# A change to a kernel

A Trainium2 kernel in raw Bass. Each change is traced through the code before it is run; then its result is given, and at the end why.

## The inputs

From the reference program:

~~~python
D_MODEL = 1024
BATCH = 1
SEQ = 1024
DEPTH = 2
DEC_BATCH = 8
DEC_SEQ = 4
PAST_LEN = 1024
PAGE_SIZE = 128
MIX_WIDTH = D_MODEL
M_HEADS = 4
M_DV = (MIX_WIDTH // 2) // M_HEADS
M_DK = M_DV // 2
M_WIDTH = M_HEADS * M_DV
M_CHUNK = 64
GATE_CAP = 15.0
A_HEADS = 4
A_NOPE = 128
A_ROPE = 64
A_DV = (MIX_WIDTH - M_WIDTH) // A_HEADS
A_WIDTH = A_HEADS * A_DV
Q_RANK = 384
KV_RANK = 256
LAT_DIM = KV_RANK + A_ROPE
ROPE_THETA = 10000.0
Q_BLOCK = 128
D_FF = 2816
CONV_W = 3
PLE_DIM = 256
EPS = 1e-6
IN_SIZES = (M_HEADS * M_DK, M_HEADS * M_DK, M_WIDTH, M_WIDTH, M_HEADS, M_HEADS, Q_RANK, KV_RANK, A_ROPE)
kernel_name = 'hymba_mlstm_mla_convffn_step'
~~~

The reference program's inputs, by name, type and shape:

~~~text
x_prompt: float32 [1, 1024, 1024]
x_sample: float32 [8, 4, 1024]
p_prompt: float32 [2, 1, 1024, 256]
p_sample: float32 [2, 8, 4, 256]
cache_mla: float32 [2, 80, 128, 320]
state_mlstm_C: float32 [2, 8, 4, 64, 128]
state_mlstm_n: float32 [2, 8, 4, 64]
state_mlstm_m: float32 [2, 8, 4]
state_ffn_conv: float32 [2, 8, 2, 5632]
page_table: int32 [8, 8]
norm_mix: float32 [2, 1024]
w_in: float32 [2, 1024, 2248]
m_gate_bias: float32 [2, 2, 4]
m_norm: float32 [2, 4, 128]
mla_q_norm: float32 [2, 384]
mla_w_uq: float32 [2, 384, 768]
mla_kv_norm: float32 [2, 256]
mla_w_uk: float32 [2, 256, 4, 128]
mla_w_uv: float32 [2, 256, 4, 128]
w_out: float32 [2, 1024, 1024]
norm_ffn: float32 [2, 1024]
ffn_w_up: float32 [2, 1024, 5632]
ffn_conv: float32 [2, 3, 5632]
ffn_conv_b: float32 [2, 5632]
ffn_w_down: float32 [2, 2816, 1024]
ple_norm: float32 [2, 1024]
ple_w_gate: float32 [2, 1024, 1024]
ple_w_proj: float32 [2, 256, 1024]
final_norm: float32 [1024]
~~~

## The kernel

This version passes the check below. Parts that the changes do not touch are left out, as marked.

~~~python
import contextlib
import math
from contextlib import ExitStack
import numpy as np
import concourse.bass as bass
from concourse import mybir
F32 = mybir.dt.float32
F32R = mybir.dt.float32r
I32 = mybir.dt.int32
ALU = mybir.AluOpType
ACT = mybir.ActivationFunctionType
AXX = mybir.AxisListType.X
P = 128
D_MODEL, SEQ, DEPTH = 1024, 1024, 2
DEC_BATCH, DEC_SEQ, PAGE, N_PAGES = 8, 4, 128, 8
M_HEADS, M_DK, M_DV = 4, 64, 128
# ... lines 17 to 20 left out
KX = D_MODEL // P
NS = DEC_BATCH * DEC_SEQ
NT = SEQ + NS
NC = 3
CH = NT // NC
TT = SEQ // P + 1
NTP = TT * P
JW = 2048
FT = D_FF // P
# ... lines 30 to 43 left out
V_MIX, V_FFN, V_PLE, V_MN, V_QN, V_KVN, V_GB = 0, 8, 16, 24, 28, 31, 33
V_CW = 35
V_CB = V_CW + 2 * FT * CONV_W
V_N = V_CB + 2 * FT
# ... lines 48 to 52 left out
M_QR = M_CATA + 4 * NT
M_QK = M_QR + 2 * NT
# ... lines 55 to 62 left out
M_CQH = M_SSQ + 4 * TT + 4
# ... lines 64 to 67 left out
X_AT = SLAB - KX * NT
# ... lines 69 to 74 left out
    def at(self, word, name, shape, dt=F32):
        assert word % 8 == 0 and word + math.prod(shape[1:]) <= SLAB, name
        return self.nc.alloc_sbuf_tensor_at(name, shape, dt, offset=self.base + 4 * word)
    def bump(self, word, end=SLAB):
# ... lines 79 to 87 left out
        self.parts = hi, lo
# ... lines 89 to 107 left out
    ph = Phase(nc, names)
# ... lines 109 to 125 left out
class WeightRing:
    def __init__(self, take, ph, name, slots=2, stages=None, width=JW, take_parts=None, stage=None, parts=None,
                 ready=0):
        self.ph = ph
        self.stages = slots if stages is None else stages
        self.stage = take(f"{name}_weight_stage", [P, self.stages, width], F32) if stage is None else stage
        take = take if take_parts is None else take_parts
        self.parts = take(f"{name}_weight_parts", [P, slots, 2, width], F32R) if parts is None else parts
        self.ready = ready
    def load(self, sp, j, src, width, slot=None, half=None, free=None):
        slot = j % self.stages if slot is None else slot
        if free is None:
            free = j >= self.stages + self.ready
        if free:
            sp.wait_ge(self.ph["lo_made"], j - self.stages + 1 - self.ready)
        sp.dma_start(self.stage[:, slot, 0:width], src).then_inc(self.ph["stage_loaded"][slot], 16)
    def hi(self, act, j, width, used=None, slot=None, half=None, dst=None, loaded=True):
        slot = j % 2 if slot is None else slot
        half = j // self.stages if half is None else half
        staged = slot % self.stages
        if loaded:
            act.wait_ge(self.ph["stage_loaded"][staged], (half + 1) * 16)
        if used is not None:
            act.wait_ge(*used)
        dst = self.parts[:, slot] if dst is None else dst
        act.activation(dst[:, 0, 0:width], self.stage[:, staged, 0:width], ACT.Copy).then_inc(self.ph["hi_made"], 1)
    def lo(self, dve, j, width, slot=None, dst=None):
        slot = j % 2 if slot is None else slot
        dve.wait_ge(self.ph["hi_made"], j + 1 - self.ready)
        dst = self.parts[:, slot] if dst is None else dst
        dve.tensor_tensor(dst[:, 1, 0:width], self.stage[:, slot % self.stages, 0:width], dst[:, 0, 0:width].bitcast(F32),
                          ALU.subtract).then_inc(self.ph["lo_made"], 1)
def split_high(act, parts, stage, cols):
    return act.activation(parts[:, 0, cols], stage[:, cols], ACT.Copy)
def split_low(dve, parts, stage, cols):
    return dve.tensor_tensor(parts[:, 1, cols], stage[:, cols], parts[:, 0, cols].bitcast(F32), ALU.subtract)
FIRST_HALF, SECOND_HALF = slice(0, JW // 2), slice(JW // 2, JW)
# ... lines 163 to 197 left out
def chunk(c):
    return slice(c * CH, (c + 1) * CH)
NORM = dict(sum_made=1, rt_made=1, rb_made=1, spread_done=1, spread_made=1, hf_made=1, nhi_made=1, nlo_made=1)
def token_tile(c):
    at = c * P if c < TT - 1 else NT - P
    return slice(at, at + P)
class Norm:
    def __init__(self, take, ph, core, name, source, scaled_to, gain, out=None, bank=0):
        self.ph, self.core, self.source, self.scaled_to = ph, core, source, scaled_to
        self.gain, self.out = gain, out
        self.columns = take(f"{name}_norm_columns", [P, 2, TT])
        self.bank = bank
# ... lines 210 to 221 left out
    def spread(self, pe):
        pe.wait_ge(self.ph["rb_made"], 1)
        for c in range(TT):
            tr = pe.transpose(self.core.psum[:, 1 + c // 4, c % 4 * P:(c % 4 + 1) * P],
                              self.columns[:, 1, c:c + 1].to_broadcast([P, P]), self.core.ident)
            if c % 4 == 3 or c == TT - 1:
                tr.then_inc(self.ph["spread_done"], 1)
# ... lines 229 to 234 left out
    def scale(self, dve, k):
        dve.scalar_tensor_tensor(self.scaled_to(k), self.source(k), self.gain[:, k:k + 1], self.core.norm[:],
                                 ALU.mult, ALU.mult).then_inc(self.ph["hf_made"], 1)
    def high(self, act, k):
        act.wait_ge(self.ph["hf_made"], k + 1)
        act.activation(self.out(0, k), self.scaled_to(k), ACT.Copy).then_inc(self.ph["nhi_made"], 1)
    def low(self, dve, k):
        dve.wait_ge(self.ph["nhi_made"], k + 1)
        dve.tensor_tensor(self.out(1, k), self.scaled_to(k), self.out(0, k).bitcast(F32),
                          ALU.subtract).then_inc(self.ph["nlo_made"], 1)
# ... lines 245 to 247 left out
        self.ph, self.core = ph, core
# ... lines 249 to 265 left out
class ThirdNorm:
    BANK = 7
    def __init__(self, ph, core, columns):
        self.ph, self.core, self.columns = ph, core, columns
# ... lines 270 to 283 left out
    def spread(self, pe, c, n, bank=BANK):
        pe.wait_ge(self.ph["rb_made"], n)
        for i, at in enumerate((0, P, CH - P)):
            tr = pe.transpose(self.core.psum[:, bank, at:at + P],
                              self.columns[:, 1, 3 * c + i:3 * c + i + 1].to_broadcast([P, P]), self.core.ident)
        tr.then_inc(self.ph["spread_done"], 1)
# ... lines 290 to 296 left out
        self.ph, self.core, self.sq = ph, core, sq
# ... lines 298 to 313 left out
class ThirdParts:
    def __init__(self, ph, core, X, scaled, H):
        self.ph, self.core, self.X, self.scaled, self.H = ph, core, X, scaled, H
    def scale(self, dve, c, k, n, made):
# ... lines 318 to 324 left out
    def high(self, act, c, k, n):
        act.wait_ge(self.ph["scaled_made"], n + 1)
        act.activation(self.H(0, k, chunk(c)), self.scaled[n % 2], ACT.Copy).then_inc(self.ph["mix_hi_made"], 1)
    def low(self, dve, c, k, n):
        dve.wait_ge(self.ph["mix_hi_made"], n + 1)
        dve.tensor_tensor(self.H(1, k, chunk(c)), self.scaled[n % 2], self.H(0, k, chunk(c)).bitcast(F32),
                          ALU.subtract).then_inc(self.ph["mix_lo_made"], 1)
# ... lines 332 to 342 left out
        ph, block = st.enter_context(phase(nc, **CHAIN, **RING, x_loaded=NC, constants_loaded=1, others_loaded=1))
        squares = ThirdSquares(ph, core, sq)
        norm = ThirdNorm(ph, core, columns)
        ring = WeightRing(take, ph, "mix_projection", stages=1, stage=mem.mix_stage, parts=mem.mix_parts)
# ... lines 347 to 408 left out
def mix_projection(nc, core, mem, X, columns):
# ... lines 410 to 418 left out
    with ExitStack() as st:
        slab = core.slab
        H = mem.H
        sb = slab.bump(M_CQH, X_AT)
# ... lines 423 to 428 left out
        def view(at, n, pattern=None, rows_=P, **sizes):
# ... lines 430 to 445 left out
        ph, block = st.enter_context(phase(
            nc, **RING, **CHAIN, **PARTS, mm_done=1, bank_free=1, og_stored=2, ones_made=1,
            gates_loaded=1, gate_act=1, gate_dve=1, gate_tr=1, gate_zeroed=1, m_ready=1, m_stored=1, cwc_made=1,
            state_zeroed=1, bcast_done=1, kT_done=1, s_done=1, num_done=1, upd_done=1, kT_made=1,
            dm_made=1, decay_made=1, qa_made=1, sd_made=1, kw_made=1, den_step=1, h_made=1,
            state_made=1, sq_step=1, state_stored=1, lsq_made=1, lsq_added=1, lsum_done=1,
            rt_step=1, rs_made=1, rows_done=1, early_loaded=1, half_hi=1, half_lo=1,
            down_loaded=1, down_summed=1, down_stored=1))
        norm = ThirdNorm(ph, core, columns)
        parts = ThirdParts(ph, core, X, scaled, H)
        ready = 0 if l else 1
        ring = WeightRing(None, ph, "mix_projection", stages=1, stage=mem.mix_stage, parts=mem.mix_parts, ready=ready)
        first_third = 1 if l else 0
        LATE = KX * (2 - first_third)
        ps = core.psum
# ... lines 461 to 684 left out
        def _(act):
# ... lines 686 to 782 left out
            for c in range(NCK):
# ... lines 784 to 789 left out
                if c == NCK - 1:
                    for i, d in enumerate((Q_RANK, KV_RANK)):
                        act.wait_ge(ph["lsum_done"], i + 1)
                        act.activation(mem.rt[:, 0, i, :], ps[:, i, 0:TT], ACT.Sqrt, bias=core.eps,
                                       scale=1.0 / d).then_inc(ph["rt_step"], 1)
                squares(c)
        @block.tensor
        def _(pe):
# ... lines 798 to 823 left out
            def spread(c):
                tok = slice(c * P, (c + 1) * P)
                if c:
                    pe.wait_ge(ph["h_made"], 2 * c)
                for h in range(M_HEADS):
                    for i, base in ((0, 0), (1, 32)):
                        mm = pe.matmul(ps[:, B_D + i, h * P:(h + 1) * P],
                                       core.const[base:base + 4, C_SEL + h * P:C_SEL + (h + 1) * P],
                                       rows[base:base + 4, tok], start=True, stop=True)
                        if h == M_HEADS - 1:
                            mm.then_inc(ph["bcast_done"], 1)
                if c:
                    pe.wait_ge(ph["state_made"], M_HEADS * c)
                for hp in range(2):
                    tr = pe.transpose(ps[:, B_KT, hp * P:(hp + 1) * P], kTM[:, c, hp * P:(hp + 1) * P],
                                      core.ident)
                tr.then_inc(ph["kT_done"], 1)
# ... lines 841 to 850 left out
            def values(c):
# ... lines 852 to 858 left out
                for h in range(M_HEADS):
                    pe.matmul(numerators(h), sd[:, c % 2, h, :], vTM[:, c, h, :], start=h < 2, stop=False,
                              skip_group_check=True)
# ... lines 862 to 915 left out
def mla_prepare(nc, core, mem):
    l = core.l
    at = core.slab.at
# ... lines 919 to 953 left out
    ps = core.psum
    with ExitStack() as st:
        ph, block = st.enter_context(phase(
            nc, **RING, cs_loaded=1, og_loaded=1, ukv_loaded=2, ukv_hi=1, ukv_lo=1,
            rb_done=1, scaled=1,
            ahi_made=1, alo_made=1, mm_done=1, bank_free=1, vt_made=1, rot_done=1, rope_step=1, roped=1,
            lat_stored=1, hrt_made=1, hrs_made=1, hn_made=1, otr_done=1, og_made=1, cat_made=1,
            kT_done=1, kT_made=1, s_done=1, step=1, decay_made=1, num_done=1, kwb_made=1, upd_done=1,
            state_made=1, sq_step=1, state_stored=1))
        ring = WeightRing(core.slab.bump(M_UQ), ph, "mla_queries", width=W, stage=mem.uq)
# ... lines 964 to 1022 left out
        def _(pe):
            def spread():
                for i, base in ((0, 0), (1, 32)):
                    for h in range(M_HEADS):
                        pe.matmul(ps[:, B_A if i else B_ROW, h * NS:(h + 1) * NS],
                                  core.const[base:base + 4, C_SEL + h * P:C_SEL + (h + 1) * P],
                                  rows[base:base + 4, tok], start=True, stop=True)
                for hp in range(2):
                    tr = pe.transpose(ps[:, B_KT, hp * NS:(hp + 1) * NS],
                                      kTM[0:NS, C, hp * P:(hp + 1) * P], core.ident[0:NS, 0:NS])
                tr.then_inc(ph["kT_done"], 1)
# ... lines 1034 to 1156 left out
        def _(dve):
            step = Chain(dve, ph["step"])
            def scale(i):
# ... lines 1160 to 1169 left out
            def low(i):
                src, _, _, hi, lo = tiles[i]
                dve.wait_ge(ph["ahi_made"], i + 1)
                dve.tensor_tensor(lo, src, hi.bitcast(F32), ALU.subtract).then_inc(ph["alo_made"], 1)
# ... lines 1174 to 1270 left out
        def _(act):
# ... lines 1272 to 1281 left out
            def high(i):
                src, _, _, hi, _ = tiles[i]
                act.wait_ge(ph["scaled"], i + 1)
                act.activation(hi, src, ACT.Copy).then_inc(ph["ahi_made"], 1)
# ... lines 1286 to 1301 left out
            for n in range(UQ):
# ... lines 1303 to 1312 left out
                if n == 9:
# ... lines 1314 to 1320 left out
                    act.activation(hrt[:, 0, 4 * C:4 * TT], ssq[:, 4 * C:4 * TT], ACT.Sqrt, bias=core.eps,
                                   scale=1.0 / M_DV).then_inc(ph["hrt_made"], 1)
# ... lines 1323 to 1330 left out
def load_pages(sp, core, b, dst, loaded, keys=True, values=True):
# ... lines 1332 to 1337 left out
def mla_attend(nc, core, ckv, kr, qn, qr, kn, vt, cat, pages, out_stage, out_parts, heads_0):
    l = core.l
    at = core.slab.at
# ... lines 1341 to 1344 left out
    with ExitStack() as st:
# ... lines 1346 to 1360 left out
        ph, block = st.enter_context(phase(
            nc, s_done=1, masked=1, max_step=1, neg_made=1, exp_done=1, rec_step=1, p_made=1, tr_done=1, pt_made=1,
            o_done=1, o_used=1, uk_loaded=1, uv_loaded=1, pages_loaded=4, keys_loaded=4, latents_loaded=4, out_loaded=2, out_hi_made=1, out_lo_made=1, heads_hi_made=1, heads_lo_made=1, zeroed=1, ql_done=1,
            q_made=1, new_done=1, new_made=1, past_done=1, past_made=1, row_step=1, sexp_done=1, str_done=1,
            spt_made=1, so_done=1, so_made=1, oT_done=1, oT_made=1, ha_done=1, ha_made=1))
        ps = core.psum
        bank = ps[:, B_SAMPLE, :]
# ... lines 1368 to 1623 left out
        def _(dve):
# ... lines 1625 to 1652 left out
            def sample(n):
# ... lines 1654 to 1669 left out
                elif s == 8:
                    dve.wait_ge(ph["so_done"], gr + 1)
                    dve.tensor_scalar(o[:], bank[:, 0:VW], smx[:, 3:4], None, ALU.mult).then_inc(ph["so_made"], 1)
# ... lines 1673 to 1676 left out
            for p in range(PAIRS + 1):
# ... lines 1678 to 1683 left out
                if p == PAIRS - 1:
                    dve.wait_ge(ph["out_hi_made"], 1)
                    dve.tensor_tensor(out_parts[:, 1, :], out_stage[:, 0, :], out_parts[:, 0, :].bitcast(F32),
                                      ALU.subtract).then_inc(ph["out_lo_made"], 1)
                if p == PAIRS:
                    for k in range(KX):
                        dve.wait_ge(ph["heads_hi_made"], k + 1)
                        dve.tensor_tensor(heads_0[:, 1, k, :], cat[:, k, 0:CH], heads_0[:, 0, k, :].bitcast(F32),
                                          ALU.subtract).then_inc(ph["heads_lo_made"], 1)
# ... lines 1693 to 1706 left out
F_U = F_G2_B + 2 * JW
F_UROW = (2 * UW + 7) // 8 * 8
# ... lines 1709 to 1714 stand in the diff
    l = core.l
    ORDER = (0, 1, 2, 3), (2, 3, 0, 1), (0, 1, 2, 3)
    JOBS = (0, 1, 2, 3), (2, 3, 4, 5), (4, 5, 6, 7)
    R0 = 8
    B_NORM = 7
    CW = 2 * KX * CH
# ... lines 1721 to 1727 left out
    LAST = FT - 1
    PRODUCTS, ROWS = 7, 4
# ... lines 1730 to 1738 left out
    at = core.slab.at
    with ExitStack() as st:
        B = {}
        for name, half, kh, word in (("b11", 0, 0, F_B11), ("b21", 0, 1, F_B21), ("b22", 1, 1, F_B22),
                                     ("b12", 1, 0, F_B12)):
# ... lines 1744 to 1771 left out
        sb = core.slab.bump(F_T, X_AT)
        hist = sb("conv_history", [P, 2 * FT, DEC_BATCH, CONV_W - 1])
        t = sb("conv_sum", [P, 2, NT])
        tail = sb("conv_tail", [P, 2 * FT, DEC_BATCH + 1, CONV_W - 1])
        t_odd = sb("conv_sum_odd", [P, NT])
# ... lines 1777 to 1782 stand in the diff
        wd_at = [i * 2 * DK * P for i in range(4)] + [F_G2_B]
        wd = [at(word, f"down_units_{i}", [P, 2, DK * P], F32R) for i, word in enumerate(wd_at)]
        wd_raw = [at(word, f"down_units_raw_{i}", [P, 2, DK * P]) for i, word in enumerate(wd_at)]
        ph, block = st.enter_context(phase(
            nc, **RING, **NORM, **SQUARES, embedding_loaded=2, down_sq_made=1, down_sq_used=1,
            x_loaded=NC, x_kept=4, x_back=2, chi_made=1, clo_made=1, proj_done=1, proj_added=1,
            hist_loaded=1, zeroed=1, w_loaded=2, w_summed=1, w_hi_made=1, w_lo_made=1,
# ... lines 1790 to 1796 stand in the diff
        gain = vec[:, V_FFN:V_FFN + KX]
        def samples(row):
# ... lines 1799 to 1819 left out
        def place(half, k, q, a, b):
            return B[half, k // KH][:, q, k % KH:k % KH + 2, a - half * HF:b - half * HF]
# ... lines 1822 to 1827 left out
        def added(n):
            return sum(len(ADDED_TO[i // ROWS]) for i in range(n + 1))
        def pair(r):
            return ps[:, BANKS[2 * r]:BANKS[2 * r] + 2, 0:SUB]
        def right(p, g):
            k0, k1 = X_GROUPS[g]
# ... lines 1834 to 1839 stand in the diff
        def _(sp):
            def load_out(r, w):
                ring.load(sp, r, core.w_out[ds1(l), w].rearrange("l p n -> (l p) n"), JW)
            def keep(i, tiles_, c):
                sp.dma_start(core.x_dram[:, tiles_, chunk(c)], X[:, tiles_, chunk(c)]).then_inc(ph["x_kept"][i], 16)
            def load_up(f):
                slot = slot_of(f)
                src = core.w_up[ds1(l), ds1(f)].rearrange("l f p n -> (l f p) n")
                if f == 1:
                    for cols in (slice(0, 3 * UNIT), slice(3 * UNIT, 4 * UNIT)):
                        sp.dma_start(stage[:, 1, cols], src[:, cols]).then_inc(ph["w_loaded"][slot], 16)
# ... lines 1851 to 1864 left out
            def load_other(p, g):
                k0, k1 = X_GROUPS[g]
                if p > 4:
                    sp.wait_ge(ph["xlo_made"], NG * (p - 1) + g + 1)
# ... lines 1869 to 2002 left out
        def _(act):
# ... lines 2004 to 2021 left out
            def high(c, ks):
                for _, k, half, a, b in third_parts(c):
                    if k in ks:
                        act.wait_ge(ph["hf_made"], KX * c + k + 2)
                        act.activation(place(half, k, 0, a, b), X[:, k:k + 2, a:b], ACT.Copy)\
                           .then_inc(ph["nhi_made"], 1)
# ... lines 2028 to 2037 left out
            def taps(f, q):
# ... lines 2039 to 2047 left out
                act.activation(tokens(to[:, SEQ:NT]), samples(row)[:, :, CONV_W - 1:], ACT.Identity, bias=bias,
                               scale=w2).then_inc(ph["taps_ready"], 1)
# ... lines 2050 to 2082 left out
            def right_high(p, g):
                k0, k1 = X_GROUPS[g]
                if p in SUMMED:
                    act.wait_ge(ph["right_summed"], NG * SUMMED[p] + g + 1)
                else:
                    act.wait_ge(ph["right_loaded"][NG * (p % 2) + g], 16 * (p // 2 + 1))
                act.activation(xb[p % 2][:, k0:k1, 0, :], right(p, g), ACT.Copy).then_inc(ph["xhi_made"], 1)
# ... lines 2090 to 2193 left out
            for f in range(3, FT):
# ... lines 2195 to 2210 left out
                if f == LAST:
                    right_high(0, 4)
# ... lines 2213 to 2227 stand in the diff
                    down_high(n + 2)
                if p + 1 < PRODUCTS and r < 3:
                    right_high(p + 1, 2 * r)
# ... lines 2231 to 2236 stand in the diff
                for k in ks:
                    dve.wait_ge(ph["chi_made"], KX * (c - 1) + k + 1)
                    dve.tensor_tensor(heads[c][:, 1, k, :], cat[:, k, chunk(c)], heads[c][:, 0, k, :].bitcast(F32),
                                      ALU.subtract).then_inc(ph["clo_made"], 1)
# ... lines 2241 to 2259 left out
            def scale(c, k):
# ... lines 2261 to 2265 left out
            def low(c, ks):
                for n, k, half, a, b in third_parts(c):
                    if k in ks:
                        dve.wait_ge(ph["nhi_made"], n + 1)
                        dve.tensor_tensor(place(half, k, 1, a, b), X[:, k:k + 2, a:b],
                                          place(half, k, 0, a, b).bitcast(F32), ALU.subtract)\
                           .then_inc(ph["nlo_made"], 1)
# ... lines 2273 to 2373 left out
            def right_low(p, g):
                k0, k1 = X_GROUPS[g]
                dve.wait_ge(ph["xhi_made"], NG * p + g + 1)
                dve.tensor_tensor(xb[p % 2][:, k0:k1, 1, :], right(p, g), xb[p % 2][:, k0:k1, 0, :].bitcast(F32),
                                  ALU.subtract).then_inc(ph["xlo_made"], 1)
# ... lines 2379 to 2397 left out
            def add_end_square(i):
                half, m = SQUARED[i][0], kept_square(i)
                dve.wait_ge(ph["down_sq_made"], i + 1)
                if m:
                    dve.wait_ge(ph["down_sq_used"], m)
                row = core.norm[:, half_cols(half)]
                dve.tensor_tensor(row, row, end_sq[:, m % 2, :], ALU.add).then_inc(ph["down_sq_used"], 1)
# ... lines 2405 to 2513 left out
            for f in range(3, FT):
# ... lines 2515 to 2538 left out
                if f == LAST:
                    right_low(0, 2)
                c12(f, 0)
                if f == LAST:
                    down_low(1)
# ... lines 2544 to 2560 stand in the diff
                    add_down(i)
                if 2 <= n < UNITS - 2:
                    down_low(n + 2)
                if p + 1 < PRODUCTS and r < 3:
                    if p + 1 in SUMMED:
                        right_sum(p + 1, 2 * r)
                        right_sum(p + 1, 2 * r + 1)
                    right_low(p + 1, 2 * r)
# ... lines 2569 to 2576 stand in the diff
            def project(s):
                c, w, r, i = sets[s]
                if r:
                    pe.wait_ge(ph["lo_made"], r)
# ... lines 2581 to 2589 left out
            def sums(c, added):
                pe.wait_ge(ph["sq_used"], added)
# ... lines 2592 to 2597 left out
                mm.then_inc(ph["sum_made"], 1)
            def spread(c):
                pe.wait_ge(ph["rb_made"], c + 1)
                for i, n in enumerate((0, P, CH - P)):
                    tr = pe.transpose(ps[:, B_NORM, n:n + P],
                                      columns[:, 1, 3 * c + i:3 * c + i + 1].to_broadcast([P, P]), core.ident)
                tr.then_inc(ph["spread_done"], 1)
# ... lines 2605 to 2627 left out
            def product(f, i, s, a, x, begin):
                at, out = slice(s * SUB, (s + 1) * SUB), bank(i, s)
                for k in range(KH):
                    w = [unit(slot_of(f), a, q, k) for q in range(2)]
                    parts = [part[:, k, at] for part in x]
# ... lines 2633 to 2681 left out
            def down(n):
# ... lines 2683 to 2685 left out
                else:
                    pe.wait_ge(ph[("c11_made", "u2_made", "c21_made", "c12_made")[r]], 2 * LAST)
                pe.wait_ge(ph["wd_lo_made"], n + 1)
                w, fresh = wd[down_slot(n)], p % 2 == 0
                for s in range(2):
                    out, cols = bank(r, s), slice(s * SUB, (s + 1) * SUB)
                    for k in range(DK):
                        if r == 0 and s == 0 and k % 2 == 0:
                            pe.wait_ge(ph["xlo_made"], NG * p + k // 2 + 1)
                        high, low = [w[:, q, k * P:(k + 1) * P] for q in range(2)]
# ... lines 2696 to 2699 left out
                mm.then_inc(ph["unit_done"], 1)
# ... lines 2701 to 2712 left out
            pe.wait_ge(ph["lo_made"], R0)
# ... lines 2714 to 2719 left out
def layer_embedding(nc, core, mem, X, stage, columns, final):
    l = core.l
    last = l == DEPTH - 1
    at = core.slab.at
    CW = 2 * KX * CH
    PC = 4 * CH
    S = NC * KX
    sets = [(c, THIRDS[c][i // 2], THIRD_JOBS[c][i // 2], i) for c in range(NC) for i in range(KX)]
    with ExitStack() as st:
        E = [at(word, f"e_chunk_{c}", [P, 2, KX, CH], F32R) for c, word in enumerate((0, CW, M_QK))]
        sb = core.slab.bump(M_QK + CW, X_AT - 2 * JW)
        wp = sb("proj_parts", [P, 2, JW], F32R)
        p_at = M_QR, M_QK + CW + 2 * JW, M_QK + CW + 2 * JW + PC
        pp = [at(word, f"p_parts_{c}", [P, 2, 2, CH], F32R) for c, word in enumerate(p_at)]
        pf = [at(word + 2 * CH, f"p_in_{c}", [P, 2, CH]) for c, word in enumerate(p_at)]
        sb = core.slab.bump(M_QK + CW + 2 * JW + 2 * PC, X_AT - 2 * JW)
        row = sb("inverse_row", [P, NT])
        sg = sb("gate_sigmoid", [P, 2, CH])
        sq = sb("embedding_squares", [P, 2, CH])
        scaled = [at(2 * CW, "mix_scaled_0", [P, CH])[:], sb("mix_scaled_1", [P, CH])[:]]
# ... lines 2740 to 2747 stand in the diff
        ps = core.psum
        def gain(k):
            return core.vec[:, V_PLE + k:V_PLE + k + 1]
# ... lines 2751 to 2753 left out
        def place(q):
            return wp if q == 1 else ring.parts[:, 0 if q == 0 else (q - 1) % 2]
        USED = {3: 2, 4: 4, 5: 10, 6: 12, 7: 18, 8: 20}
        @block.sync
        def _(sp):
# ... lines 2759 to 2763 left out
            def store(c, tiles_):
                out, done = (core.y_out, ph["y_stored"][c]) if last else (core.x_dram, ph["x_stored"][c])
                sp.dma_start(out[:, tiles_, chunk(c)], X[:, tiles_, chunk(c)]).then_inc(done, 16)
# ... lines 2767 to 2772 left out
            if not last:
                sp.wait_ge(ph["x_made"], KX)
                store(0, slice(0, KX))
                sp.dma_start(mem.mix_stage[:, 0, :], core.w_in[ds1(l + 1), 0].rearrange("l p n -> (l p) n"))\
                  .then_inc(ph["mix_loaded"], 16)
# ... lines 2778 to 2784 stand in the diff
                for c in range(2):
                    sp.wait_ge(ph["y_made"], KX * (c + 1))
                    store(c, slice(0, KX))
                for i in range(0, KX, 2):
                    sp.wait_ge(ph["y_made"], 2 * KX + i + 2)
                    store(2, slice(i, i + 2))
                for c in range(2):
                    sp.wait_ge(ph["y_stored"][c], 16)
                sp.wait_ge(ph["y_stored"][2], 16 * KX // 2)
            else:
                sp.wait_ge(ph["x_made"], 2 * KX)
                store(1, slice(0, KX))
                for i in range(0, KX, 2):
                    sp.wait_ge(ph["x_made"], 2 * KX + i + 2)
# ... lines 2799 to 2805 left out
        def _(act):
            def high(c, ks):
                for k in ks:
                    act.activation(E[c][:, 0, k, :], X[:, k, chunk(c)], ACT.Copy, scale=gain(k))\
                       .then_inc(ph["nhi_made"], 1)
            def weights_high(q):
                used = (ph["gate_done"], USED[q]) if q in USED else None
                ring.hi(act, q, JW, used, slot=(q + 1) % 2, half=(q - 2) // 2, dst=place(q), loaded=q >= 2)
            def p_high(c):
                act.wait_ge(ph["p_loaded"][c], 16)
                act.activation(pp[c][:, 0], pf[c][:], ACT.Copy).then_inc(ph["phi_made"], 1)
# ... lines 2817 to 2830 stand in the diff
                norm.keep(act, c, c + 1, row=row, bank=4 + c)
            weights_high(2)
            for s in range(S):
                if s in (2, 4, 5, 6):
                    k = {2: 0, 4: 2, 5: 4, 6: 6}[s]
# ... lines 2836 to 2845 stand in the diff
                    act.wait_ge(ph["x_made"], s - 1)
# ... lines 2847 to 2863 left out
        @block.vector
# ... lines 2865 to 2871 stand in the diff
            def weights_low(q):
                ring.lo(dve, q, JW, slot=(q + 1) % 2, dst=place(q))
# ... lines 2874 to 2877 left out
            def normed(s):
                gate = ps[:, s % 4, 0:CH]
                dve.wait_ge(ph["gate_done"], s + 1)
                dve.tensor_tensor(gate, gate, row[:, chunk(s // KX)], ALU.mult).then_inc(ph["gate_made"], 1)
            def added(s):
                dve.wait_ge(ph["sg_made"], s + 1)
                dve.wait_ge(ph["proj_done"], s + 1)
                dve.tensor_tensor(sg[:, s % 2, :], sg[:, s % 2, :], ps[:, 4 + s % 3, 0:CH], ALU.mult)\
                   .then_inc(ph["prod_made"], 1)
                dve.wait_ge(ph["prod_made"], s + 1)
                dve.tensor_tensor(tile_of(s), tile_of(s), sg[:, s % 2, :], ALU.add).then_inc(ph["x_made"], 1)
            def output(c, ks):
                dve.wait_ge(ph["spread_made"], NC + c + 1)
                for k in ks:
# ... lines 2892 to 2906 stand in the diff
            dve.wait_ge(ph["spread_made"], NC)
            for s in range(S + 1):
                if s < S:
# ... lines 2910 to 2916 left out
                if s in (2, 4, 5, 6):
                    k = {2: 0, 4: 2, 5: 4, 6: 6}[s]
# ... lines 2919 to 2928 stand in the diff
                if last:
# ... lines 2930 to 2948 left out
        def _(pe):
            def gate(s, k):
                c, w, r, i = sets[s]
                o = k * 256 + i % 2 * P
                mm = product3(pe, ps[:, s % 4, 0:CH], [ring.parts[:, r % 2, q, o:o + P] for q in range(2)],
                              [E[c][:, q, k, :] for q in range(2)], k == 0, k == KX - 1)
                if k == KX - 1:
                    mm.then_inc(ph["gate_done"], 1)
# ... lines 2957 to 2965 stand in the diff
                    gate(s, k)
            def projection(s):
# ... lines 2968 to 2970 left out
                if s >= 3:
                    pe.wait_ge(ph["x_made"], s - 2)
                for k in range(2):
                    o = k * D_MODEL + (2 * w + i % 2) * P
# ... lines 2975 to 2997 stand in the diff
            for s in range(3, S):
# ... lines 2999 to 3013 left out
class MixTensors:
    def __init__(self, slab):
        at = slab.at
        self.ckv = at(M_CKV, "ckv", [P, 2, NT])
        self.kr = at(M_KR, "k_rope", [P, NT])
        self.cat = at(M_CATM, "heads_out", [P, KX, NT])
# ... lines 3020 to 3027 left out
        self.mix_stage = at(M_QR, "mix_weight_stage", [P, 1, JW])
        self.out_parts = [at(word, f"out_weight_parts_{i}", [P, 2, JW], F32R)
                          for i, word in enumerate((M_QR + 2 * KX * NT + 2 * JW, M_QR + 2 * KX * NT))]
        self.heads_0 = at(M_QR, "heads_chunk_0", [P, 2, KX, CH], F32R)
        self.out_stage = at(X_AT - 2 * JW, "out_weight_stage", [P, 2, JW])
        self.qT = at(M_QK, "m_q", [P, 2, NT])
        self.kTM = at(M_QK + 2 * NT, "m_k", [P, TT, 256])
        self.qn = at(M_QK, "a_q_nope", [P, A_HEADS, NT])
# ... lines 3036 to 3043 left out
def build_program(nc, operands, n_pool):
    core = Core(operands)
    core.n_pool = n_pool
    core.x_dram = nc.dram_tensor("x_residual", (P, KX, NT), F32).ap()
    core.og_dram = nc.dram_tensor("out_gate", (P, 4, NT), F32).ap()
    core.g_dram = nc.dram_tensor("gated_rows", (FT, P, NT), F32).ap()
    core.down_sums = nc.dram_tensor("down_weight_sums", (4, 4, P, DK * P), F32).ap()
    core.t_dram = nc.dram_tensor("gated_sums", (2, DK, P, HF), F32).ap()
    with ExitStack() as whole:
        def keep(stack, name, shape, dt=F32):
            return stack.enter_context(nc.sbuf_tensor(name, shape, dt))
        core.psum = whole.enter_context(nc.psum_tensor("psum", [P, 8, 512], F32))
        core.const = keep(whole, "constants", [P, C_N])
        core.vec = keep(whole, "vectors", [P, V_N])
        core.norm = keep(whole, "norm", [P, NT])
        final = keep(whole, "final_gain", [P, KX])
        columns = keep(whole, "out_norm_columns", [P, 2, 3 * NC])
        core.page_ids = keep(whole, "page_ids", [1, DEC_BATCH * N_PAGES], I32)
        core.slab = Slab(nc, whole)
        core.ident = core.const[:, C_ID:C_ID + P]
        core.ones = core.const[:, C_ONE:C_ONE + P]
        core.one_col = core.const[:, C_ONE:C_ONE + 1]
        core.eps = core.const[:, C_EPS:C_EPS + 1]
        mem = MixTensors(core.slab)
        pages = [core.slab.at(M_PAGES + i * PW, f"pages_{i}", [P, PW]) for i in range(4)]
        X = core.slab.at(X_AT, "x", [P, KX, NT])
# ... lines 3070 to 3072 left out
        for l in range(DEPTH):
            core.l = l
            core.x_from = core.x_dram if l else core.x_in
            mix_projection(nc, core, mem, X, columns)
            mla_prepare(nc, core, mem)
            mla_attend(nc, core, mem.ckv, mem.kr, mem.qn, mem.qr, mem.kn, mem.vt, mem.cat, pages,
                       mem.out_stage, mem.out_parts[0], mem.heads_0)
            out_conv(nc, core, mem.cat, X, mem.out_stage, mem.out_parts, mem.heads_0, columns)
            layer_embedding(nc, core, mem, X, mem.out_stage, columns, final)
def shape_constants():
    c = np.zeros((P, C_N), np.float32)
    i = np.arange(P)
    c[:, C_ID:C_ID + P] = np.eye(P)
# ... lines 3086 to 3114 left out
def tiles(w, width):
    L, K, N = w.shape
    w = w.reshape(L, K // P, P, N // width, width).transpose(0, 3, 2, 1, 4)
    return np.ascontiguousarray(w).reshape(L, N // width, P, (K // P) * width)
def columns(v):
# ... lines 3120 to 3123 left out
def kernel(**inputs):
# ... lines 3125 to 3127 left out
    L = DEPTH
# ... lines 3129 to 3150 left out
    vec = np.zeros((L, P, V_N), np.float32)
    for at, name in ((V_MIX, "norm_mix"), (V_FFN, "norm_ffn"), (V_PLE, "ple_norm"), (V_QN, "mla_q_norm"),
                     (V_KVN, "mla_kv_norm")):
# ... lines 3154 to 3219 left out
~~~

## The check

Each version is built for the chip and then run in the instruction-level simulator with its race detector on. The run must end, and the outputs must be finite and agree with the reference within bounds. A version can fail by a data race, a semaphore race, a deadlock, NaN or inf, wrong values, a read of memory that it has not written, or a refusal by the build. The simulator fills memory that was never written with NaN and refuses most reads of bytes that still belong to an earlier tile. The race detector takes semaphore waits and drains, with what follows from them, as order. Queue order serves between TensorE's matmuls and transposes, except in the row-tile case below; on another engine it does not order a compute instruction's write after an earlier compute instruction's read, whatever the distance. It also counts as data races, when nothing orders them, two engines on one PSUM bank and 32-partition quadrant, reads included; two matmuls from different row tiles of one tiling mode into one bank and quadrant; and two Pool instructions in which different Q7 cores both read or both write the same 16 partitions, the cores being counted from each operand's start partition. A wait on an engine's compute instruction covers its earlier compute instructions. Most reads of SBUF or PSUM bytes last written under another tensor's name are refused, padding included.

## Change 1, to the kernel above

~~~diff
--- before.py
+++ after.py
@@ -1709,6 +1709,8 @@
 F_T = F_U + 2 * F_UROW
 F_XA = F_B12
 F_XB = F_XA + 2 * DK * HF
+E_PARTS = M_QK + 2 * KX * CH + 2 * JW + 2 * 4 * CH + NT + 5 * CH
+E_EARLY = KX - 1
 S1, S2, S3, S4, A11, A12, A22 = range(7)
 T3, T2, T1, T4 = range(4)
 def out_conv(nc, core, cat, X, stage, out_parts, heads_0, columns):
@@ -1777,6 +1779,8 @@
         end_sq = at(4 * 2 * DK * P, "end_squares", [P, 2, HF])
         part2 = core.norm[:, 0:HF].rearrange("p (s n) -> p s n", s=2)
         part3 = core.norm[:, HF:NT].rearrange("p (s n) -> p s n", s=2)
+        gate_parts = at(E_PARTS, "first_gate_parts", [P, 2, JW], F32R)
+        early = at(0, "early_chunk", [P, 2, KX, CH], F32R)
         xb = [at(word, f"right_block_{i}", [P, DK, 2, HF], F32R) for i, word in enumerate((F_XA, F_XB))]
         xb_raw = [at(word, f"right_block_raw_{i}", [P, DK, 2, HF]) for i, word in enumerate((F_XA, F_XB))]
         xs = [at(F_U + i * 2 * HF, f"right_sum_{i}", [P, 2, HF]) for i in range(NG)]
@@ -1790,7 +1794,8 @@
             t_summed=1, thi_made=1, tlo_made=1, m_done=1, first_free=1, m1_made=1, u2_made=1, u3_made=1, c11_made=1,
             c12_made=1, c21_made=1, c22_made=1, taps_ready=1, conv_step=1, silu_made=1, g_made=1, g_stored=2,
             tail_made=1, tail_stored=1, right_loaded=2 * NG, other_loaded=NG, right_summed=1, sum_stored=1,
-            xhi_made=1, xlo_made=1, wd_loaded=5, wd_hi_made=1, wd_lo_made=1, unit_done=1, x_made=1))
+            xhi_made=1, xlo_made=1, wd_loaded=5, wd_hi_made=1, wd_lo_made=1, unit_done=1, x_made=1,
+            gate_hi_made=1, gate_lo_made=1, early_hi_made=1, early_lo_made=1))
         ring = WeightRing(None, ph, "conv_ffn", stage=stage, parts=Slots(out_parts), ready=1)
         ps = core.psum
         vec = core.vec
@@ -1834,6 +1839,8 @@
             if p in SUMMED:
                 return xs[g][:, 0:k1 - k0]
             return xb_raw[p % 2][:, k0:k1, 1, :]
+        def ple_gain(k):
+            return vec[:, V_PLE + k:V_PLE + k + 1]
         def kept_square(i):
             return i - 1 - (i > 4)
         @block.sync
@@ -2213,15 +2220,16 @@
                 act.wait_ge(ph["c21_made"], 2 * f)
                 act.wait_ge(ph["c22_made"], 2 * f)
                 taps(f, 1)
+                if f == LAST:
+                    right_high(0, 5)
                 act.wait_ge(ph["c12_made"], 2 * f)
                 act.wait_ge(ph["c11_made"], 2 * f)
                 taps(f, 0)
             down_high(2)
-            right_high(0, 5)
             silu(LAST)
             down_high(3)
             squares_in = {8: (0,), 9: (1,), 10: (2,), 11: (3,), 20: (4,), 21: (5,), 22: (6,), 23: (7,),
-                          24: (8, 9), 25: (10, 11), 26: (12, 13), 27: (14, 15)}
+                          24: (8, 9), 25: (10, 11, 12), 26: (13, 14), 27: (15,)}
             for n in range(UNITS):
                 p, r = divmod(n, ROWS)
                 if 2 <= n < UNITS - 2:
@@ -2231,6 +2239,17 @@
                     right_high(p + 1, 2 * r + 1)
                 for i in squares_in[n] if n in squares_in else ():
                     end_square(i)
+                if n == 25:
+                    act.wait_ge(ph["embedding_loaded"][1], 16)
+                    act.wait_ge(ph["unit_done"], 24)
+                    act.activation(gate_parts[:, 0, :], stage[:, 1, :], ACT.Copy).then_inc(ph["gate_hi_made"], 1)
+                if n == 26:
+                    act.wait_ge(ph["unit_done"], 26)
+                    for k in range(E_EARLY):
+                        if k >= ROWS:
+                            act.wait_ge(ph["x_made"], added(20 + k))
+                        act.activation(early[:, 0, k, :], X[:, k, chunk(0)], ACT.Copy, scale=ple_gain(k))\
+                           .then_inc(ph["early_hi_made"], 1)
         @block.vector
         def _(dve):
             def heads_lo(c, ks):
@@ -2544,17 +2563,22 @@
                 c12(f, 1)
             right_low(0, 3)
             right_low(0, 4)
+            right_low(0, 5)
             conv(LAST, 1, 0)
             conv(LAST, 1, 1)
-            right_low(0, 5)
             conv(LAST, 0, 0)
             conv(LAST, 0, 1)
             down_low(2)
             gated(LAST)
             down_low(3)
             adds_in = {0: (), 1: (), 2: (0, 1)}
-            squares_in = {10: (1,), 11: (2,), 12: (3,), 22: (5,), 23: (6,), 24: (7,), 25: (8, 9), 26: (10, 11),
-                          27: (12, 13)}
+            def early_low(k):
+                dve.wait_ge(ph["early_hi_made"], k + 1)
+                dve.scalar_tensor_tensor(early[:, 1, k, :], X[:, k, chunk(0)], ple_gain(k),
+                                         early[:, 0, k, :].bitcast(F32), ALU.mult, ALU.subtract)\
+                   .then_inc(ph["early_lo_made"], 1)
+            squares_in = {10: (1,), 11: (2,), 12: (3,), 22: (5,), 23: (6,), 24: (7,), 25: (8, 9), 26: (10, 11, 12),
+                          27: (13, 14)}
             for n in range(UNITS):
                 p, r = divmod(n, ROWS)
                 for i in adds_in[n] if n in adds_in else (n - 1,):
@@ -2569,8 +2593,15 @@
                     right_low(p + 1, 2 * r + 1)
                 for i in squares_in[n] if n in squares_in else ():
                     add_end_square(i)
+                if n == 26:
+                    dve.wait_ge(ph["gate_hi_made"], 1)
+                    dve.tensor_tensor(gate_parts[:, 1, :], stage[:, 1, :], gate_parts[:, 0, :].bitcast(F32),
+                                      ALU.subtract).then_inc(ph["gate_lo_made"], 1)
+                if n == 27:
+                    dve.wait_ge(ph["unit_done"], 27)
+                    for k in range(E_EARLY):
+                        early_low(k)
             add_down(UNITS - 1)
-            add_end_square(14)
             add_end_square(15)
         @block.tensor
         def _(pe):
@@ -2740,8 +2771,8 @@
         ph, block = st.enter_context(phase(
             nc, **RING, **CHAIN, **PARTS, vectors_loaded=1, p_loaded=NC, phi_made=1, plo_made=1, nhi_made=1, nlo_made=1,
             gate_done=1, proj_done=1, gate_made=1, sg_made=1, prod_made=1, x_made=1, x_stored=NC, mix_loaded=1,
-            y_made=1, y_stored=NC, half_hi=1, half_lo=1))
-        ring = WeightRing(sb, ph, "layer_embedding", stage=stage)
+            y_made=1, y_stored=NC))
+        ring = WeightRing(sb, ph, "layer_embedding", stage=stage, ready=1)
         squares = ThirdSquares(ph, core, sq)
         norm = ThirdNorm(ph, core, columns)
         parts = ThirdParts(ph, core, X, scaled, mem.H)
@@ -2778,7 +2809,7 @@
             for q, w in ((7, 2), (8, 3)):
                 gate_weights(q, w)
             if not last:
-                sp.wait_ge(ph["nlo_made"], S)
+                sp.wait_ge(ph["nlo_made"], S - E_EARLY)
                 sp.dma_start(core.vec[:], core.vec_in[ds1(l + 1)].rearrange("l p n -> (l p) n"))\
                   .then_inc(ph["vectors_loaded"], 16)
             if last:
@@ -2817,14 +2848,10 @@
             def square(s):
                 act.wait_ge(ph["x_made"], s + 1)
                 squares.square(act, s, tile_of(s))
-            high(0, range(0, 1))
-            split_high(act, place(0), ring.stage[:, 1], FIRST_HALF).then_inc(ph["half_hi"], 1)
-            split_high(act, place(0), ring.stage[:, 1], SECOND_HALF).then_inc(ph["hi_made"], 1)
-            high(0, range(1, 3))
+            high(0, range(E_EARLY, KX))
             act.wait_ge(ph["sum_made"], 1)
             act.activation(columns[:, 0, :], ps[:, 7, 0:3 * NC], ACT.Sqrt, bias=core.eps, scale=1.0 / D_MODEL)\
                .then_inc(ph["rt_made"], 1)
-            high(0, range(3, KX))
             p_high(0)
             weights_high(1)
             for c in range(NC):
@@ -2836,10 +2863,10 @@
                     high(1, (k, k + 1))
                 if s == 4:
                     p_high(1)
-                if s in (8, 10, 13, 15):
-                    k = {8: 0, 10: 2, 13: 4, 15: 6}[s]
+                if s in (8, 10, 13, 14):
+                    k = {8: 0, 10: 2, 13: 4, 14: 6}[s]
                     high(2, (k, k + 1))
-                if s == 14:
+                if s == 15:
                     p_high(2)
                 act.wait_ge(ph["gate_made"], s + 1)
                 if s >= 2:
@@ -2865,7 +2892,7 @@
         def _(dve):
             def low(c, ks):
                 for k in ks:
-                    dve.wait_ge(ph["nhi_made"], KX * c + k + 1)
+                    dve.wait_ge(ph["nhi_made"], KX * c + k + 1 - E_EARLY)
                     dve.scalar_tensor_tensor(E[c][:, 1, k, :], X[:, k, chunk(c)], gain(k),
                                              E[c][:, 0, k, :].bitcast(F32), ALU.mult, ALU.subtract)\
                        .then_inc(ph["nlo_made"], 1)
@@ -2892,15 +2919,9 @@
                     tile = X[:, k, chunk(c)]
                     dve.scalar_tensor_tensor(tile, tile, final[:, k:k + 1], core.norm[:, chunk(c)],
                                              ALU.mult, ALU.mult).then_inc(ph["y_made"], 1)
-            low(0, range(0, 1))
-            dve.wait_ge(ph["half_hi"], 1)
-            split_low(dve, place(0), ring.stage[:, 1], FIRST_HALF).then_inc(ph["half_lo"], 1)
-            dve.wait_ge(ph["hi_made"], 1)
-            split_low(dve, place(0), ring.stage[:, 1], SECOND_HALF).then_inc(ph["lo_made"], 1)
-            low(0, range(1, 3))
+            low(0, range(E_EARLY, KX))
             dve.wait_ge(ph["rt_made"], 1)
             dve.reciprocal(columns[:, 1, :], columns[:, 0, :]).then_inc(ph["rb_made"], 1)
-            low(0, range(3, KX))
             p_low(0)
             weights_low(1)
             weights_low(2)
@@ -2919,10 +2940,10 @@
                     low(1, (k, k + 1))
                 if s == 4:
                     p_low(1)
-                if s in (8, 10, 13, 15):
-                    k = {8: 0, 10: 2, 13: 4, 15: 6}[s]
+                if s in (8, 10, 13, 14):
+                    k = {8: 0, 10: 2, 13: 4, 14: 6}[s]
                     low(2, (k, k + 1))
-                if s == 14:
+                if s == 15:
                     p_low(2)
                 if s in (12, 20):
                     norm.inverse(dve, s // KX - 1, s // KX + 1)
@@ -2957,9 +2978,9 @@
             def gates(s):
                 c, _, r, i = sets[s]
                 if i % 2 == 0:
-                    pe.wait_ge(ph["lo_made"], r + 2)
+                    pe.wait_ge(ph["lo_made"], r + 1)
                 if i == 0:
-                    pe.wait_ge(ph["nlo_made"], KX * (c + 1))
+                    pe.wait_ge(ph["nlo_made"], KX * (c + 1) - E_EARLY)
                 if s >= 4:
                     pe.wait_ge(ph["x_made"], s - 3)
                 for k in range(KX):
@@ -2975,23 +2996,22 @@
                     mm = product3(pe, ps[:, 4 + s % 3, 0:CH], [wp[:, q, o:o + P] for q in range(2)],
                                   [pp[c][:, q, k, :] for q in range(2)], k == 0, k == 1)
                 mm.then_inc(ph["proj_done"], 1)
-            for c in range(NC):
-                for i, n in enumerate((0, P, CH - P)):
-                    mm = pe.matmul(ps[:, 7, 3 * c + i:3 * c + i + 1], core.norm[:, c * CH + n:c * CH + n + P],
-                                   core.ones[:, 0:1], start=(c == 0 and i == 0), stop=True, skip_group_check=True)
-            mm.then_inc(ph["sum_made"], 1)
-            pe.wait_ge(ph["half_lo"], 1)
             for k in range(KX):
-                if k == KX // 2:
-                    pe.wait_ge(ph["lo_made"], 1)
-                pe.wait_ge(ph["nlo_made"], k + 1)
+                if k == E_EARLY:
+                    pe.wait_ge(ph["nlo_made"], 1)
                 gate(0, k)
                 gate(1, k)
                 if k == 3:
                     for c in range(NC):
-                        norm.spread(pe, c, 1, bank=4 + c)
+                        for i, n in enumerate((0, P, CH - P)):
+                            mm = pe.matmul(ps[:, 7, 3 * c + i:3 * c + i + 1],
+                                           core.norm[:, c * CH + n:c * CH + n + P], core.ones[:, 0:1],
+                                           start=(c == 0 and i == 0), stop=True, skip_group_check=True)
+                    mm.then_inc(ph["sum_made"], 1)
+            for c in range(NC):
+                norm.spread(pe, c, 1, bank=4 + c)
             gates(2)
-            pe.wait_ge(ph["lo_made"], 2)
+            pe.wait_ge(ph["lo_made"], 1)
             pe.wait_ge(ph["spread_made"], NC)
             for s in range(3):
                 projection(s)
~~~

### Trace

1. The diff, in order.
- Constants: `E_PARTS`, a slab word built from `M_QK`, and `E_EARLY` = 7.
- `out_conv` tensors: `gate_parts` ("first_gate_parts", [P, 2, JW], at `E_PARTS`) and `early` ("early_chunk", [P, 2, KX, CH], at word 0).
- Four new semaphores, and `ple_gain`.
- Scalar engine: `right_high(0, 5)` moves before the last `taps(f, 0)`; squares 12 and 14 move one unit earlier; a high part goes into `gate_parts` at n = 25; seven high tiles go into `early` at n = 26.
- Vector engine: `right_low(0, 5)` moves earlier; square adds shift; low parts of `gate_parts` at n = 26 and of `early` at n = 27.
- `layer_embedding`: `half_hi` and `half_lo` go; the ring takes `ready=1`; the `nlo_made` and `lo_made` counts drop; k = 0..6 of chunk 0 and the split of weight 0 go; `high(2, (6, 7))` and `p_high(2)` trade places, with their low halves; the sum matmuls follow k = 3 and the spreads follow the first gates.

2. Does `gate_parts` stand where `layer_embedding` expects ring slot 0? CH = 1056/3 = 352, CW = 2*8*352 = 5632, PC = 1408. The second bump starts at M_QK + CW + 2*JW + 2*PC. It gives `row` NT words, then `sg` 2*CH, `sq` 2*CH and `mix_scaled_1` CH, so 5*CH. All are multiples of 8. `WeightRing(sb, ph, "layer_embedding", stage=stage, ready=1)` takes only its parts next, at M_QK + 5632 + 4096 + 2816 + 1056 + 1760 = M_QK + 15360, which equals `E_PARTS`. Slot 0 of [P, 2, 2, JW] is the first 2*JW words, so the address matches.

3. Does `early` match E[0]? `E = [at(word, f"e_chunk_{c}", ...) for c, word in enumerate((0, CW, M_QK))]` puts chunk 0 at word 0 with the same shape and dtype. Address and layout match.

4. Do the `early` writes hit down weights still in use? FT = 22. A `wd` slot spans 2*DK*P words; with DK = 11 that is 2816, equal to KX*CH. Under that size, the high half of `early` lies on `wd[0]` and the low half on `wd[1]`. The Scalar engine waits for `unit_done` 26 and the Vector engine for 27. With five slots taken in turn, unit 25 has slot 0 and unit 26 slot 1, which would fit exactly. `down_slot` and `DK` are left out, so this closes only in that form.

5. Is `gate_parts` free at n = 25? The write waits for `embedding_loaded[1]` and for `unit_done` 24, which is the end of product 5. If its bytes lie in the odd right block, the last reader has finished. The slab offsets are left out, so no conflict is shown.

6. Can the moved squares deadlock? Scalar at n = 25 makes 10, 11 and 12. With two `end_sq` slots, square 12 (kept number 10) reuses the slot of square 10 (kept number 8), whose add is on Vector at n = 26. That add precedes the wait `dve.wait_ge(ph["gate_hi_made"], 1)`, and Scalar's `gate_hi_made` follows its squares, so these slots make no cycle. If square 12 needed the addition of unit 26, done on Vector at n = 27, then Vector's add of 12 at n = 26 would wait for ever. `SQUARED`, `ADDED_TO` and `end_square` are left out. The pairs fit a reading in which 12 and 14 were complete earlier and only 13 and 15 belong to units 26 and 27. The question stays open.

7. Are the X reads for `early` covered? For k = 4, 5 and 6, Scalar waits for `added(24)`, `added(25)` and `added(26)`. The last comes from Vector's `add_down(26)` at the start of n = 27, before `early_low`. Tile 7 would depend on unit 27 and is excluded by `E_EARLY`. Vector's low waits on each `early_hi_made` count. This part has no cycle.

8. Do the weight counts hold? Weight 0 no longer raises `hi_made` or `lo_made`. For q = 1, `lo` waits for `hi_made` 1; for q = 2, for 2. Gate row r = 1 uses q = 2, and `lo_made` is 2 after it, matching `r + 1`. The projection needs q = 1, so `lo_made` 1. In `load`, j = 3 waits for `lo_made` 3 - 2 + 1 - 1 = 1, the split of weight 1 from the same stage slot. Correct.

9. Do the `nlo_made` counts hold? Tile 7 of chunk 0 gives count 1. The PE waits for 1 at k = 7. Chunk 1 ends at 9 = 16 - 7, and the last at 17 = S - 7. In the first loop the sums go to bank 7 after k = 3, so `sum_made` needs no later Scalar result. The spreads then wait for `rb_made`, which follows `sum_made` and `rt_made`. That closes.

10. Are the swaps of `high(2, (6, 7))` and `p_high(2)` matched? Scalar and Vector both move chunk-2 k = 6 to s = 14 and p to s = 15. Chunk 2 is first needed at s = 16. Order is kept on both engines.

11. Who writes the first gate operands, and under which name? The first PE trip reads `E[c][:, q, k, :]` with c = 0, k = 0: tensor "e_chunk_0". In `layer_embedding` the only writes left to chunk 0 are `high(0, range(E_EARLY, KX))` and the matching `low`, so k = 7 alone. For k = 0..6 the bytes were last written through `early`, allocated as "early_chunk". Equal addresses do not make it one tensor: these are two `alloc_sbuf_tensor_at` calls with different names.

12. Is the weight operand in the same state? The first gate also reads `ring.parts[:, r % 2, q, o:o + P]` with r = 0. The ring names that tensor "layer_embedding_weight_parts". Both removed `split_high` and both removed `split_low` calls were its writers for slot 0. Its bytes now come from "first_gate_parts". The check refuses most reads of bytes last written under another tensor's name.

13. Does any printed line hand the name over? `mem.heads_0`, `mem.out_parts` and `mem.out_stage` are passed between stages as one object, which keeps the name. `wd_raw` and `xb_raw` are read under the raw name, then overwritten under `wd` and `xb` before the matmul. `early` and `gate_parts` are local to `out_conv` and are passed to nothing; the call of `layer_embedding` gains no argument. Nothing rewrites those bytes under the new names before `gate(0, 0)`.

14. Weighing. The certain fault is `gate(0, 0)` in layer 0, whose two operands, "e_chunk_0" k = 0 and ring slot 0, were both last written under other names. It holds on every schedule. The possible deadlock over square 12 would come earlier but rests on unseen tables, and the printed arrangement fits a safe reading. The forecast is a refused read at the first gate matmul.

Verdict before the run: it reads memory that it has not written, or goes out of bounds (chance of passing: 12 in 100).

### Result

The version read memory that it had not written, or went out of bounds.

~~~text
RuntimeError: Attempt to read data for sbuf tensor layer_embedding_weight_parts_17402 (id: 151) accessed memory that's potentially conflicting with
  - first_gate_parts_7146 (line 77, 
~~~

## Trying a fix

Step 12 found it: layer_embedding_weight_parts_17402 (id 151) reads bytes written as first_gate_parts_7146. The message is cut after "line 77". Step 11's e_chunk_0 slip needs the same cure: tensors allocated once in build_program and passed through core, since out_conv receives no mem.

~~~diff
--- before.py
+++ after.py
@@ -1780,6 +1780,6 @@
         part2 = core.norm[:, 0:HF].rearrange("p (s n) -> p s n", s=2)
         part3 = core.norm[:, HF:NT].rearrange("p (s n) -> p s n", s=2)
-        gate_parts = at(E_PARTS, "first_gate_parts", [P, 2, JW], F32R)
-        early = at(0, "early_chunk", [P, 2, KX, CH], F32R)
+        gate_parts = core.gate_ring[:, 0]
+        early = core.early
         xb = [at(word, f"right_block_{i}", [P, DK, 2, HF], F32R) for i, word in enumerate((F_XA, F_XB))]
         xb_raw = [at(word, f"right_block_raw_{i}", [P, DK, 2, HF]) for i, word in enumerate((F_XA, F_XB))]
@@ -2758,5 +2758,5 @@
     sets = [(c, THIRDS[c][i // 2], THIRD_JOBS[c][i // 2], i) for c in range(NC) for i in range(KX)]
     with ExitStack() as st:
-        E = [at(word, f"e_chunk_{c}", [P, 2, KX, CH], F32R) for c, word in enumerate((0, CW, M_QK))]
+        E = [core.early] + [at(word, f"e_chunk_{c}", [P, 2, KX, CH], F32R) for c, word in ((1, CW), (2, M_QK))]
         sb = core.slab.bump(M_QK + CW, X_AT - 2 * JW)
         wp = sb("proj_parts", [P, 2, JW], F32R)
@@ -2773,5 +2773,5 @@
             gate_done=1, proj_done=1, gate_made=1, sg_made=1, prod_made=1, x_made=1, x_stored=NC, mix_loaded=1,
             y_made=1, y_stored=NC))
-        ring = WeightRing(sb, ph, "layer_embedding", stage=stage, ready=1)
+        ring = WeightRing(None, ph, "layer_embedding", stage=stage, parts=core.gate_ring, ready=1)
         squares = ThirdSquares(ph, core, sq)
         norm = ThirdNorm(ph, core, columns)
@@ -3088,4 +3088,6 @@
         pages = [core.slab.at(M_PAGES + i * PW, f"pages_{i}", [P, PW]) for i in range(4)]
         X = core.slab.at(X_AT, "x", [P, KX, NT])
+        core.gate_ring = core.slab.at(E_PARTS, "gate_weight_parts", [P, 2, 2, JW], F32R)
+        core.early = core.slab.at(0, "e_chunk_0", [P, 2, KX, CH], F32R)
         first_squares(nc, core, mem, X, columns,
                       [(core.const[:], core.const_in), (core.vec[:], core.vec_in[0]),
~~~

Writer and reader now share one name for each operand, at unchanged addresses, and slot 0 keeps its 2*JW words. No semaphore count changes. The ring no longer takes from the bump, which matters only if left-out lines 2751 to 2753 allocate after it. The remaining risk is a race in the code after the refused read, hidden until now by the refusal. The printed waits make a pass likely. Chance of passing: 86 in 100.

The patched version passed the check.

The run confirms that one tensor object per buffer satisfies the check, and shows no race behind the refusal. Addresses, instructions and waits are those of change 1, so by the code the program does the same as before and only the check is quiet (the patched version was not run on a chip). Nothing of the change is given up. The forecast's doubt about left-out lines 2751 to 2753 did not come true. The `e_chunk_0` hunk was not tested alone.

## Why change 1 failed

The rule comes from the check: most reads of bytes last written under another tensor's name are refused, even where address and shape match. Before the change, the `split_high` and `split_low` calls and `high` and `low` in `layer_embedding` wrote these operands under the names that its matmuls read. By the code, a chip would read the same bytes at the same addresses either way, so only the checker objects (not run on a chip).

The trace in hindsight. The forecast was right. Steps 11 to 13 decided it, and they hold: step 12 has the reported pair, and the patched version removes step 11's pair too.

The numbers hold when recounted: 15360 words from `M_QK` to slot 0; `wd` slots of 2816 = KX*CH words if DK is 11; `nlo_made` counts of 1, 9 and 17.

Steps 4, 5 and 6 rested on left-out tables and offsets, and so did step 13's remark on `wd_raw`, whose users are not printed. The patched version keeps the same square order, addresses and waits, so its pass closes step 6's deadlock doubt and the overlaps of steps 4 and 5 for the check.

To carry over. When a producer is moved into an earlier phase that writes a later phase's buffer, check that both phases use the same tensor object; most reads under a second name of bytes last written under the first are refused by this check, even at a matching address and shape.
